# A change to a kernel

A Trainium2 kernel in Tile. Each change is traced through the code before it is run; then its result is given, and at the end why.

## The inputs

From the reference program:

~~~python
D_MODEL = 1024
BATCH = 1
SEQ = 512
DEPTH = 2
GRID_W = 64
CTX_LEN = 256
BLOCK_Q = 128
ROPE_THETA = 10000.0
EPS = 1e-6
NEG_INF = -1e30
N_BRANCH = 4
BRANCH_W = D_MODEL // N_BRANCH
HEAD_DIM = 64
A_HEADS = BRANCH_W // HEAD_DIM
A_Q_RANK = D_MODEL // 4
A_KV_RANK = D_MODEL // 8
A_NOPE = 64
A_ROPE = 32
A_V = BRANCH_W // A_HEADS
B_HEADS = BRANCH_W // HEAD_DIM
B_KV_HEADS = 2
WINDOW = 128
C_HEADS = BRANCH_W // HEAD_DIM
NA_KH = 8
NA_KW = 16
NA_QROWS = BLOCK_Q // GRID_W
D_HEADS = BRANCH_W // HEAD_DIM
D_KV_HEADS = 2
A_COLS = A_Q_RANK + A_KV_RANK + A_ROPE
B_COLS = (B_HEADS + 2 * B_KV_HEADS) * HEAD_DIM
C_COLS = 3 * C_HEADS * HEAD_DIM
D_COLS = (D_HEADS + 2 * D_KV_HEADS) * HEAD_DIM
IN_COLS = A_COLS + B_COLS + C_COLS + D_COLS
N_GROUPS = 4
EXPERTS_PER_GROUP = 8
N_EXPERTS = N_GROUPS * EXPERTS_PER_GROUP
TOP_K_IN_GROUP = 2
EXPERT_FF = D_MODEL // 4
MOE_BLOCK = 128
kernel_name = 'hybrid_gated_mixers_hier_moe_dit'
_drawn_inputs = setup_inputs
def setup_inputs(seed: int = 0) -> dict:
    key = jax.random.key(seed)
    keys = iter(jax.random.split(key, 40))
    L, D = DEPTH, D_MODEL
    def normal(shape, std=1.0):
        return std * jax.random.normal(next(keys), shape, jnp.float32)
    def dense(shape, fan_in, gain=1.0):
        return normal(shape, gain * fan_in ** -0.5)
    def norm_gain(shape):
        return 1.0 + normal(shape, 0.01)
    return {
        'x': normal((BATCH, SEQ, D)),
        'c': normal((BATCH, D)),
        'ctx': normal((BATCH, CTX_LEN, D)),
        'c_ctx': normal((D,)),
        'w_mod': dense((L, D, 6 * D), D, 0.5),
        'b_mod': normal((L, 6 * D), 0.01),
        'g_norm_mix': norm_gain((L, D)),
        'w_in': dense((L, D, IN_COLS), D),
        'g_q_a': norm_gain((L, A_Q_RANK)),
        'w_q_b': dense((L, A_Q_RANK, A_HEADS * (A_NOPE + A_ROPE)), A_Q_RANK),
        'g_kv_a': norm_gain((L, A_KV_RANK)),
        'w_kv_b': dense((L, A_KV_RANK, A_HEADS * (A_NOPE + A_V)), A_KV_RANK),
        'sink_b': normal((L, B_HEADS), 0.5),
        'rpb_c': normal((L, C_HEADS, 2 * NA_KH - 1, 2 * NA_KW - 1), 0.1),
        'g_q_d': norm_gain((L, HEAD_DIM)),
        'g_k_d': norm_gain((L, HEAD_DIM)),
        'w_gate': dense((L, N_BRANCH, D, D), D),
        'b_gate': normal((L, N_BRANCH, D), 0.01),
        'w_branch': dense((L, N_BRANCH, BRANCH_W, D), BRANCH_W),
        'w_out': dense((L, D, D), D),
        'g_norm_ffn': norm_gain((L, D)),
        'w_group': dense((L, D, N_GROUPS), D),
        'b_group': normal((L, N_GROUPS), 0.01),
        'w_router': dense((L, D, N_EXPERTS), D),
        'b_router': normal((L, N_EXPERTS), 0.01),
        'w_ff1': dense((L, N_EXPERTS, D, EXPERT_FF), D),
        'w_ff3': dense((L, N_EXPERTS, D, EXPERT_FF), D),
        'w_ff2': dense((L, N_EXPERTS, EXPERT_FF, D), EXPERT_FF),
        'g_final': norm_gain((D,)),
    }
def setup_inputs(seed=0):
    import zlib
    import numpy as np
    out = dict(_drawn_inputs(seed))
    spreads = {}
    factors = {'b_mod': 3.255,
     'g_norm_mix': 8.0,
     'g_q_a': 8.0,
     'g_kv_a': 8.0,
     'sink_b': 8.0,
     'rpb_c': 8.0,
     'g_q_d': 8.0,
     'g_k_d': 8.0,
     'b_gate': 8.0,
     'g_norm_ffn': 3.826,
     'b_group': 4.387,
     'b_router': 5.921,
     'g_final': 5.482}
    for name, (base, spread) in spreads.items():
        noise = np.random.default_rng([zlib.crc32(name.encode()), seed]).standard_normal(out[name].shape)
        drawn = base * np.exp(spread * noise) if base else spread * noise
        out[name] = jnp.asarray(drawn.astype(out[name].dtype))
    for name, factor in factors.items():
        out[name] = (out[name] * factor).astype(out[name].dtype)
    return out
~~~

## The kernel

This version passes the check below. Parts that the changes do not touch are left out, as marked.

~~~python
import math
from contextlib import ExitStack, nullcontext
import numpy as np
import concourse.bass as bass
import concourse.tile as tile
from concourse import mybir
F32 = mybir.dt.float32
F32R = mybir.dt.float32r
BF = mybir.dt.bfloat16
I32 = mybir.dt.int32
AF = mybir.ActivationFunctionType
ALU = mybir.AluOpType
# ... lines 13 to 121 left out
        self.gen, self.deps, self.lat, self.slots, self.need = gen, deps, lat, slots, need
        self.on, self.done, self.t, self.ready = False, False, 0.0, 0.0
# ... lines 124 to 146 left out
        it.on = True
# ... lines 148 to 153 left out
        for cls, after in self.used:
# ... lines 155 to 200 left out
class Build:
# ... lines 202 to 204 left out
    def slot(self, dt=F32, name="slot"):
        if self.fl:
            self.fl.free -= 1
        return self.slots.tile([128, SLOT], dt, name=name, tag="slot", bufs=NSLOT)
# ... lines 209 to 224 left out
        return self.slots.tile([128, SLOT], dt, name=name, tag="gslot", bufs=NGSLOT)
# ... lines 226 to 281 left out
            self.slots = E(tc.tile_pool(name="slots", bufs=1))
# ... lines 283 to 495 left out
    def nop(self, give=0, fn=None):
# ... lines 497 to 1180 left out
    def route(self, t0, n, lt, last):
# ... lines 1182 to 1186 left out
        rev, rev4 = (self.tk[:, None, 0:m].to_broadcast([128, n, m]) for m in (32, 4))
        gm, gd, gx, gi = sm("gm", n), sm("gd", n, 4), sm("gx", n, 4), sm("gi", n)
        V.tensor_reduce(gm, g, axis=AX.X, op=ALU.max)
        V.tensor_tensor(gd, g, bc(gm, 4), op=ALU.subtract)
        ge, gw = sm("ge", n, 4), sm("gw", n)
        nc.scalar.activation(ge, gd, AF.Exp)
        V.scalar_tensor_tensor(gx, gd, 0.0, rev4, op0=ALU.is_equal, op1=ALU.mult)
        V.tensor_reduce(gi, gx, axis=AX.X, op=ALU.max)
        V.tensor_tensor(gx, rev4, bc(gi, 4), op=ALU.not_equal)
        I, v = sm("I", 2, n), sm("v", 2, n)
        rt = self.gslot(name="rt")[:, :128 * n].rearrange("p (k n e) -> p k n e", k=4, n=n)
        em, c, oh = rt[:, 0], rt[:, 1], rt[:, 2:4]
        for i in range(n):
            q = lambda ap: ap[:, i].rearrange("p (a b) -> p a b", a=4)
            V.scalar_tensor_tensor(q(em), gx[:, i, :, None].to_broadcast([128, 4, 8]), -BIG, q(e), op0=ALU.mult, op1=ALU.add)
        for k in range(2):
            V.tensor_reduce(v[:, k], em, axis=AX.X, op=ALU.max)
            V.tensor_tensor(c, em, bc(v[:, k], 32), op=ALU.is_equal)
            V.tensor_tensor(c, c, rev, op=ALU.mult)
            V.tensor_reduce(I[:, k], c, axis=AX.X, op=ALU.max)
            V.tensor_tensor(oh[:, k], rev, bc(I[:, k], 32), op=ALU.is_equal)
            if k == 0:
                V.scalar_tensor_tensor(em, oh[:, 0], -BIG, em, op0=ALU.mult, op1=ALU.add)
        M = self.sm.tile([128, n, 32], BF, name="M", tag="M", bufs=2)
        V.tensor_tensor(M, oh[:, 0], oh[:, 1], op=ALU.add)
        self.M += [M[:, i] for i in range(n)]
        ex, den = sm("ex", n), sm("den", n)
        V.tensor_tensor(ex, v[:, 1], v[:, 0], op=ALU.subtract)
        nc.scalar.activation(ex, ex, AF.Exp)
        yield self.LT["route"], ("bk",)
        ps = self.bank()
        f.use("bk", self.LT["tps"])
        pv = ps[:, :32 * n].rearrange("p (n e) -> p n e", n=n)
        for i in range(n):
            for j in range(t0 + i):
                self.mat(pv[:, i], self.oneb, self.M[j], start=j == 0, stop=False)
            self.mat(pv[:, i], self.trib, M[:, i], start=t0 + i == 0, stop=True)
        if t0 == 0:
            self.jobs = self.experts()
        jobs = self.jobs
        if last:
            pc = self.bank()
            f.use("bk", self.LT["tps"])
            for j, m in enumerate(self.M):
                self.mat(pc[:, :32], self.oneb, m, start=j == 0, stop=j == len(self.M) - 1)
        with self.tc.manual_schedule(engines={mybir.EngineType.DVE}) if last else nullcontext():
            V.scalar_tensor_tensor(self.R[:, t0:t0 + n], M, -1000.0, pv, op0=ALU.mult, op1=ALU.add)
            jobs[0].prep(t0, n)
            if last:
                self.xg = [self.sm.tile([128, D], F32, name="xg", tag="rows", bufs=3) for i in range(2)]
                for x in self.xg:
                    nc.gpsimd.memset(x, 0.0)
                self.nx = 0
                yield self.LT["rank"], ("bk",)
                jobs[0].index()
                jobs[0].fetch()
                self.overflow_count(pc[:, :32])
            jobs[1].prep(t0, n)
            if last:
                yield 0.0, ("bk",)
                jobs[1].index()
        V.tensor_reduce(gw, ge, axis=AX.X, op=ALU.add)
        V.reciprocal(gw, gw)
        V.tensor_scalar(den, ex, 1.0, None, op0=ALU.add)
        V.reciprocal(den, den)
        w = sm("w", 2, n)
        V.scalar_tensor_tensor(w[:, 0], den, 0.5, gw, op0=ALU.mult, op1=ALU.mult)
        V.tensor_tensor(w[:, 1], w[:, 0], ex, op=ALU.mult)
        for k in range(2):
            V.tensor_tensor(oh[:, k], oh[:, k], bc(w[:, k], 32), op=ALU.mult)
        W = oh[:, 0]
        V.tensor_tensor(W, W, oh[:, 1], op=ALU.add)
        for i in range(3):
            q = self.wp[:, t0:t0 + n, i]
            nc.scalar.activation(q, W, AF.Copy)
            if i < 2:
                V.tensor_tensor(W, W, q, op=ALU.subtract)
    def moe(self):
        nc, l = self.nc, self.l
        ng = 2 if self.wc else 1
# ... lines 1267 to 1281 stand in the diff
        if self.stop == 10 * l + 5:
            return
        return self.combine()
    def experts(self):
        l = self.l
        parts = [(p, z, i) for p in range(16) for i in range(6) for z in range(2)]
        W = {}
        def load(n):
            while len(W) < n:
                p, z, i = parts[len(W)]
                W[p, z, i] = self.expert(l * NE + 16 * z + p, i)
        def weights(p):
            load(max(PRE[l], 12 * p + 12))
            return lambda z, i: W[p, z, i]
        self.preload = lambda: load(PRE[l])
        return [Pair(self, p, lambda p=p: weights(p)) for p in range(16)]
    def pairs(self, jobs):
        prev, (xT, a) = None, self.turned(jobs[0].xg, 2)
        jobs[2].prep()
        for step in a:
            step()
        for p, job in enumerate(jobs):
            g = []
            if p + 2 < len(jobs):
                g = [jobs[p + 2].find]
            if p + 3 < len(jobs):
                jobs[p + 3].prep()
            W = job.weights()
            if p + 1 == len(jobs) and self.l < NL - 1:
                self.mix = self.mix_rows(self.l + 1)
                self.start(self.l + 1)
            h, t, y = self.products(W, xT)
            c = [lambda i=i, pv=prev: self.add(i, 128, *pv) for i in range(self.nt)] if prev else []
            xT, a = self.turned(jobs[p + 1].xg, 2) if p + 1 < len(jobs) else (None, [])
            steps = dict(h=h, c=c, a=a, t=[t], g=g)
            for key in MORDER[self.l].split():
                if steps[key]:
                    steps[key].pop(0)()
            prev = self.result(y(), job, 128)
        for i in range(self.nt):
            x = self.slot(name="x")
            self.add(i, 128, *prev, x)
            self.x1[i] = x
    def gather(self, ix, n):
        nc = self.nc
        if n == 128:
            xg = self.xg[self.nx % 2]
            self.nx += 1
        else:
            xg = self.gslot(name="xge")
            nc.gpsimd.memset(xg, 0.0)
        nc.gpsimd.indirect_dma_start(out=xg[:n], out_offset=None, in_=self.h2d,
                                     in_offset=bass.IndirectOffsetOnAxis(ap=ix[:n, 0:1], axis=0),
                                     bounds_check=self.nt * 128 - 1, oob_is_err=False)
        return xg
    def turned(self, xg, nz):
        nc = self.nc
        s = slice(0, 64 * nz)
        xT = self.gslot(name="xT").rearrange("p (k n) -> p k n", k=8)
        def step(q):
            tp = self.bank().rearrange("p (k n) -> p k n", k=4)
            for i in range(4):
                nc.tensor.transpose(tp[:, i, s], xg[s, (4 * q + i) * 128:(4 * q + i + 1) * 128], self.ident[s, s])
            nc.scalar.activation(xT[:, 4 * q:4 * q + 4, s], tp[:, :, s], AF.Copy)
        return lambda k, z: xT[:, k, 64 * z:64 * z + 64], [lambda q=q: step(q) for q in range(2)]
    def expert(self, e, i):
        w = self.slot(name="e%d" % i)
        src = self.a["w13"][e, :, i * SLOT:(i + 1) * SLOT] if i < 4 else self.a["w2"][e, :, (i - 4) * SLOT:(i - 3) * SLOT]
        self.nc.sync.dma_start(w, src)
        return w
    def overflow_count(self, cnt):
        nc = self.nc
        V = nc.vector
        over = self.gslot(name="over")[:, :352].rearrange("p (e n) -> p e n", e=32)
        V.tensor_tensor(over, cnt[:, :, None].to_broadcast([128, 32, 11]),
                        self.tk[:, None, 96:107].to_broadcast([128, 32, 11]), op=ALU.is_gt)
        no = self.sm.tile([128, 1], F32, name="nof", tag="nof")
        V.tensor_reduce(no, over.rearrange("p e n -> p (e n)"), axis=AX.X, op=ALU.add)
        self.nover = self.sm.tile([128, 1], I32, name="nover", tag="nover")
        V.tensor_copy(self.nover, no)
    def overflow_list(self):
        nc = self.nc
        V = nc.vector
        sm = lambda shape, nm, dt=F32: self.sm.tile(shape, dt, name=nm, tag=nm)
        io = self.iota[0:32]
        ps = self.bank()
        for j, M in enumerate(self.M):
            nc.tensor.matmul(ps[0:32, 0:64], M, self.oneb[:, 0:64], start=j == 0, stop=j == len(self.M) - 1)
        cnt = sm([32, 1], "cnt")
        V.tensor_copy(cnt, ps[0:32, 0:1])
        F = sm([32, 11], "ovF")
        V.tensor_scalar(F, io[:, 40:51], cnt, None, op0=ALU.is_lt)
        nb = sm([32, 1], "nb")
        V.tensor_reduce(nb, F, axis=AX.X, op=ALU.add)
        nbb = sm([32, 64], "nbb", BF)
        V.tensor_copy(nbb, nb.to_broadcast([32, 64]))
        ps = self.bank()
        nc.tensor.matmul(ps[0:32, 0:64], self.trib[0:32, 0:32], nbb, start=True, stop=True)
        J = sm([32, 11], "ovJ")
        V.tensor_scalar(J, io[:, 1:12], ps[0:32, 0:1], None, op0=ALU.add)
        V.tensor_tensor(J, J, F, op=ALU.mult)
        has = self.gslot(name="has")[0:32, 0:264].rearrange("p (a b) -> p a b", a=24)
        V.tensor_tensor(has, J[:, None, :].to_broadcast([32, 24, 11]),
                        io[:, 1:25, None].to_broadcast([32, 24, 11]), op=ALU.is_equal)
        val = sm([32, 3, 24], "ovv")
        V.tensor_reduce(val[:, 2], has, axis=AX.X, op=ALU.max)
        V.tensor_tensor(has, has, io[:, None, 1:12].to_broadcast([32, 24, 11]), op=ALU.mult)
        V.tensor_reduce(val[:, 1], has, axis=AX.X, op=ALU.add)
        V.tensor_scalar(val[:, 0], val[:, 2], self.iota[0:32, 38:39], None, op0=ALU.mult)
        valb = sm([32, 72], "ovvb", BF)
        V.tensor_copy(valb, val.rearrange("p a b -> p (a b)"))
        ps = self.bank()
        nc.tensor.matmul(ps[:, 0:72], self.oneb[0:32, :], valb, start=True, stop=True)
        self.LE, self.LR = sm([128, 26], "LE"), sm([128, 26], "LR")
        V.memset(self.LE, 0.0)
        V.memset(self.LR, 12.0)
        V.tensor_copy(self.LE[:, :24], ps[:, 0:24])
        V.tensor_scalar(self.LR[:, :24], ps[:, 48:72], -12.0, 12.0, op0=ALU.mult, op1=ALU.add)
        V.tensor_tensor(self.LR[:, :24], self.LR[:, :24], ps[:, 24:48], op=ALU.add)
    def extra(self, le, lr):
        job = Pair(self, None, None, le, lr, 1)
        job.prep()
        job.find()
        xT, steps = self.turned(job.xg, 1)
        for step in steps:
            step()
        h, t, y = self.products(job.weights(), xT, 1)
        for step in h + [t]:
            step()
        r = self.result(y(), job, 64)
# ... lines 1412 to 1448 left out
    def result(self, Y, job, n):
# ... lines 1450 to 1452 left out
        tok, con = job.tok, job.con
# ... lines 1454 to 1461 left out
        for h in range(2):
            c = slice(h * 512, (h + 1) * 512)
            V.scalar_tensor_tensor(y[s, c], Y[h][s, :], job.w[s], G[s, c], op0=ALU.mult, op1=ALU.mult)
# ... lines 1465 to 1489 left out
class Pair:
# ... lines 1491 to 1497 left out
            self.at = b.sm.tile([128, nt, 2, 64], BF, name="at", tag="at", bufs=2)
        at = self.at
# ... lines 1500 to 1537 left out
    def owners(self):
        b, nz, n, nc = self.b, self.nz, 64 * self.nz, self.b.nc
        V = nc.vector
        ps = b.bank()
        for t in range(b.nt):
            nc.tensor.matmul(ps[:n, 0:3 * nz], self.at[:, t, :nz].rearrange("p z s -> p (z s)"), self.wx[:, t],
                             start=t == 0, stop=t == b.nt - 1)
        self.w = b.sm.tile([128, 1], F32, name="w", tag="w", bufs=4)
        for z in range(nz):
            sl = slice(64 * z, 64 * z + 64)
            V.tensor_reduce(self.w[sl], ps[sl, z:3 * nz:nz], axis=AX.X, op=ALU.add)
        self.con = []
        if b.wc:
            for i, op in enumerate((ALU.is_lt, ALU.is_gt)):
                c = b.sm.tile([128, 1], F32, name="con", tag="con", bufs=8)
                V.tensor_scalar(c[:n], self.tok[:n], SEQ - 0.5, None, op0=op)
                self.con.append(c)
    def fetch(self):
        self.xg = self.b.gather(self.ix, 64 * self.nz)
    def find(self):
        self.index()
        self.fetch()
        self.owners()
# ... lines 1561 to 1563 left out
        b, nc = self.b, self.b.nc
        V = nc.vector
        w13 = b.a["w13"].rearrange("e p (i n) -> (e p i) n", i=4)
        w2 = b.a["w2"].rearrange("e p (i n) -> (e p i) n", i=2)
        rows, W = [], {}
        for z in range(self.nz):
            row = b.sm.tile([128, 1], F32, name="wrow", tag="wrow", bufs=2)
            V.tensor_scalar(row, self.er[:, 0, z:z + 1], 128.0, float(b.l * NE * 128), op0=ALU.mult, op1=ALU.add)
            V.tensor_tensor(row, row, b.iota[:, 38:39], op=ALU.add)
            rows.append(row)
        def load(z, i):
            if (z, i) not in W:
                wi = b.sm.tile([128, 1], I32, name="wi", tag="wi", bufs=6)
                V.tensor_scalar(wi, rows[z], 4.0 if i < 4 else 2.0, float(i % 4), op0=ALU.mult, op1=ALU.add)
                if self.nz == 1 and i >= 2:
                    w = W[z, i] = W[z, i - 2]
                else:
                    w = W[z, i] = b.slot(name="e%d" % i)
                nc.gpsimd.indirect_dma_start(out=w, out_offset=None, in_=w13 if i < 4 else w2,
                                             in_offset=bass.IndirectOffsetOnAxis(ap=wi, axis=0))
            return W[z, i]
        if self.nz == 2:
            for i in range(6):
                for z in range(2):
                    load(z, i)
        return load
class Half:
    def __init__(self, b, kind):
        self.b, self.kind = b, kind
    def alloc(self, part):
        b, kind = self.b, self.kind
        s = lambda nm: b.slot(F32R, nm)
        h2 = lambda ap: ap.rearrange("p (h n) -> p h n", h=2)
        h1 = lambda ap: ap.rearrange("p (h n) -> p h n", h=1)
        if "v" in part and not hasattr(self, "V"):
            self.V = b.sm.tile([128, 6, 64 if kind == "g" else 128], F32, name="V", tag="V", bufs=NV)
        if "q" in part:
            sq, self.sc = h2(s("sq")), s("sc")
            self._q = [sq, h2(self.sc[:, 0:512])]
            if kind == "a":
                self.sd = s("sd")
                self._qr = [h2(s("qr")), h2(self.sd[:, 512:1024])]
        if "k" in part:
            sc = self.sc
            if kind == "g":
                sk = s("sk")
                self._k = [[h1(sk[:, 0:512]), h1(sc[:, 512:768])], [h1(sk[:, 512:1024]), h1(sc[:, 768:1024])]]
            else:
                kh, kl = s("kh"), s("kl")
                sd = self.sd if kind == "a" else s("sd")
                self._k = [[h2(kh), h2(sc[:, 512:1024])], [h2(kl), h2(sd[:, 0:512])]]
    def _tok(self, pair, t0, n):
        return pair[0][:, :, t0:t0 + n] if t0 < 512 else pair[1][:, :, t0 - 512:t0 - 512 + n]
    def q(self, t0, n):
        return self._tok(self._q, t0, n)
    def qr(self, t0, n):
        return self._tok(self._qr, t0, n)
    def k(self, hl, t0, n):
        return self._tok(self._k[hl], t0, n)
    def kh(self, hl, j, t0, n):
        return self.k(hl, t0, n)[:, j if self.kind != "g" else 0]
    def v(self, j, t):
        return self.V[:, t, 0:64] if self.kind == "g" else self.V[:, t, 64 * j:64 * j + 64]
NSLOT = 30
QS = 8
QM = False
H2L = True
H2P = ()
RB = ((3, 3), (2, 2))
POOLP = (0, 1, 2, 3, 4, 5)
MORDER = ("h h h c h c h h c h c h g a a c t c", "h h h c h h c h h h g a a c t c")
NAHEAD, POOLN, NG = 2, (1, 2, 3, 4, 5), 6
NGSLOT = 6
NPT = 6
NP = 3
NV = 2
NT1 = 8
NT2 = 3
GE = False
UPOOL = (3,)
# ... lines 1644 to 1650 stand in the diff
          Tc=800.0, pt=268.0, pv=1000.0, oacc=479.0, gacc=900.0, merge=3000.0, th=8000.0, mod=1500.0,
          load=6000.0, x=1980.0, h2=536.0, h2T=1725.0, x1=1100.0, x2=1200.0, rank=800.0, route=5250.0),
      dict(row=180.0, rows=3000.0, norm=3900.0, evac=2000.0, bacc=1950.0, bt=1320.0, dacc=2860.0, dt=3600.0, lacc=2000.0, lt=3887.0, uacc=1500.0,
          ut=2200.0, kacc=1148.0, kt=1300.0, cacc=3750.0, vacc=1050.0, tps=1800.0, tps2=2588.0, S=5850.0, Sb=500.0, T=5100.0,
          Tc=800.0, pt=383.0, pv=1690.0, oacc=479.0, gacc=900.0, merge=3000.0, th=4800.0, mod=1500.0,
          load=6000.0, x=1980.0, h2=536.0, h2T=1984.0, x1=1100.0, x2=1200.0, rank=800.0, route=9450.0))
def kernel(**inputs):
    import concourse.bacc as _bacc
    import concourse.tile as _tile
    from concourse.bass_utils import run_bass_kernel_spmd as _run
    nc = _bacc.Bacc("TRN2", target_bir_lowering=False, num_devices=1)
    arrays, aps = {}, {}
    for name, v in prep(**{k: np.asarray(v) for k, v in inputs.items()}).items():
        v = np.ascontiguousarray(v)
        arrays[f"in_{name}_dram"] = v
        aps[name] = nc.dram_tensor(f"in_{name}_dram", v.shape, mybir.dt.from_np(v.dtype), kind="ExternalInput").ap()
    out = nc.dram_tensor("out_0_dram", (1, SEQ, D), F32, kind="ExternalOutput").ap()
    with _tile.TileContext(nc) as tc:
        Build(tc, aps, out).run()
    r = _run(nc, [arrays], core_ids=[0])
    return r.results[0]["out_0_dram"]
~~~

## The check

Each version is built for the chip and then run in the instruction-level simulator with its race detector on. The run must end, and the outputs must be finite and agree with the reference within bounds. A version can fail by a data race, a semaphore race, a deadlock, NaN or inf, wrong values, a read of memory that it has not written, or a refusal by the build. The simulator fills memory that was never written with NaN and refuses most reads of bytes that still belong to an earlier tile. Tile gives a tile its slot at its first write; tiles of one tag take their slots in the order in which the code first writes them, while other ready work may be reordered; a deadlock over slots is found when the kernel is built. The race detector takes semaphore waits and drains, with what follows from them, as order. Queue order serves between TensorE's matmuls and transposes, except in the row-tile case below; on another engine it does not order a compute instruction's write after an earlier compute instruction's read, whatever the distance. It also counts as data races, when nothing orders them, two engines on one PSUM bank and 32-partition quadrant, reads included; two matmuls from different row tiles of one tiling mode into one bank and quadrant; and two Pool instructions in which different Q7 cores both read or both write the same 16 partitions, the cores being counted from each operand's start partition. A wait on an engine's compute instruction covers its earlier compute instructions. Most reads of SBUF or PSUM bytes last written under another tensor's name are refused, padding included.

## Change 1, to the kernel above

~~~diff
--- before.py
+++ after.py
@@ -1267,15 +1267,16 @@
         self.gt2 = [self.row_tile("gt2", 5, r) for r in range(ng)]
         self.preload()
         jobs = self.jobs
-        for job in jobs[:2]:
-            job.owners()
-        self.overflow_list()
         first = 2 if l == 0 else 0
         n = nc.values_load(self.nover[0:1, 0:1], min_val=0, max_val=24)
         with self.tc.For_i(first, n, 1) as j:
+            self.overflow_list()
             self.extra(self.LE[:, bass.ds(j, 1)], self.LR[:, bass.ds(j, 1)])
         jobs[1].fetch()
+        for job in jobs[:2]:
+            job.owners()
         if l == 0:
+            self.overflow_list()
             jobs = jobs[:PEX] + [Pair(self, None, None, self.LE[:, 0:2], self.LR[:, 0:2])] + jobs[PEX:]
         with self.tc.manual_schedule(engines={mybir.EngineType.PE}):
             self.pairs(jobs)
@@ -1644,7 +1645,7 @@
 FILL = (0.8, 0.4)
 WINDOW = 80
 ORDER = (1, 0, 2, 3)
-PEX = 2
+PEX = 3
 PRE = (26, 26)
 LT = (dict(row=300.0, rows=3000.0, norm=3000.0, evac=2000.0, bacc=1300.0, bt=2200.0, dacc=5148.0, dt=3600.0, lacc=2000.0, lt=2990.0, uacc=1500.0,
           ut=2200.0, kacc=1350.0, kt=1300.0, cacc=3750.0, vacc=1050.0, tps=1800.0, tps2=1208.0, S=4500.0, Sb=500.0, T=5100.0,
~~~

### Trace

1. The hunks, in diff order.
 - `moe`, before the loop: `owners()` for `jobs[:2]` and one `overflow_list()` go away. They touch tags `at`, `w`, `con`, `gslot` ("has"), the small overflow tags `LE`/`LR`, and PSUM banks.
 - Loop body: `self.overflow_list()` now runs before `self.extra(...)`.
 - After the loop: `owners()` for `jobs[:2]` follows `jobs[1].fetch()`.
 - Layer 0 only: a second `overflow_list()` comes before the extra `Pair` is built.
 - `PEX` goes from 2 to 3, so the layer 0 overflow pair sits at list index 3.

2. Is `self.LE` set before `self.LE[:, bass.ds(j, 1)]` reads it? In the body, `overflow_list()` is a statement ahead of the call, so `self.LE, self.LR = sm(...)` runs first. `V.memset(self.LE, 0.0)` and the copies write all 26 columns. In layer 0, the `Pair` built from `self.LE[:, 0:2]` gets the tile made after the loop, written unconditionally even if the loop runs no trips. Layer 1 has no reader outside the loop. Names close.

3. Are the values the same on each trip? `overflow_list` reads `self.M`, `self.oneb`, `self.trib` and `self.iota`. The printed body code writes none of them, so trips j = 2, 3, ..., n-1 recompute the same list. Column j still selects block j. Only time is added.

4. Which `at` tiles are live on loop entry? `route` calls `jobs[0].prep(t0, n)` and `jobs[1].prep(t0, n)`. The printed line in `Pair` is `self.at = b.sm.tile([128, nt, 2, 64], BF, name="at", tag="at", bufs=2)`. Two pairs prepared means both slots of the tag are taken: slot 0 by `jobs[0].at`, slot 1 by `jobs[1].at`.

5. Who reads them last? `index()` reads are not printed, but `owners` is: `nc.tensor.matmul(ps[:n, 0:3 * nz], self.at[:, t, :nz]..., self.wx[:, t], ...)`. A slot is free only after all accessors of its tile. Before the change, both `owners()` calls stood ahead of `For_i`, so both slots could be released before the loop. Now these matmuls stand after it.

6. Does the loop body need an `at` slot? `extra` builds `Pair(self, None, None, le, lr, 1)`, then calls `job.prep()` and `job.find()`. `find` calls `self.owners()`, which reads `self.at[:, t, :nz]` with nz = 1. So this pair also needs its own `at`, and the only printed assignment is the one with tag `at` and bufs 2. The condition around it is left out. It has to hold for this fresh object unless an unseen branch sets `self.at` otherwise; the printed `at = self.at` follows for every caller.

7. First body trip by hand. Tile 1 = `jobs[0].at`, held until `jobs[0].owners()`. Tile 2 = `jobs[1].at`, held until `jobs[1].owners()`. Tile 3 = the extra pair's `at`, whose first write asks for a slot and finds 2 of 2 held. The release of tile 1 depends on matmuls placed after `For_i`. Can the scheduler pull those ahead? The loop body is a control-flow block; each `owners()` first writes a PSUM bank (`ps = b.bank()`), and the body's `overflow_list()` first writes banks ahead of it in the code, so by the order of first writes within a tag `owners()` stays behind the loop. The body waits for a release behind the loop, and the release waits for the loop to end. This is a cycle, independent of `n`, since the body is built regardless of the trip count.

8. Other tags. Two `w` tiles from `jobs[:2]` plus the extra pair's one stay within bufs 4. `jobs[1].fetch()` still follows the loop and writes the second of `self.xg`; the extra pair uses `xge` from `gslot`. The "has" tile is a temporary consumed within `overflow_list`, so it can release its `gslot`.

9. `PEX` = 3: `pairs` preps list index 2 up front and index 3 at p = 0, then finds it at p = 1, with `LE` long since written. `weights(2)` loads up to 36 parts before the overflow pair asks for its 12 slots. At p = 2 the preloaded pair's weights come first, in order; with `NSLOT` 30, earlier pairs' slots free as their products finish. No reordering of needs appears there.

10. Weighing: steps 2, 3, 8 and 9 show no wrong value or stale read. Step 7 is met on every schedule, when slots are assigned at build: the third `at` tile has no slot because both holders are last read behind the loop. The forecast is a deadlock over slots of tag `at`, with the unprinted condition of `prep` as the remaining doubt.

Verdict before the run: it deadlocks (chance of passing: 6 in 100).

### Result

The version deadlocked.

~~~text
DeadlockException: Deadlock detected!
Tile at_10181 (needed by I-10131, BassTileLoopBlock from kernel.py::1272) is waiting for a slot of tag 'at' (without tag= or offset=, a tile's tag is its name) of pool 'sn0' (bufs=2); all of that tag's slots are held by at_9790, at_9792.
If the tiles on a line above must be live at the same time, raise bufs= for their tag or give some of them another tag.
  line 1669, in kernel: with _tile.TileContext(nc) as tc:
~~~

## Trying a fix

Step 7 found it: at_9790 and at_9792 are the tiles of `jobs[0]` and `jobs[1]`, and at_10181 is the extra pair's inside the loop block. One slot freed before `For_i` suffices, so only `jobs[0].owners()` returns there, without spending more SBUF.

~~~diff
--- before.py
+++ after.py
@@ -1268,4 +1268,5 @@
         self.preload()
         jobs = self.jobs
+        jobs[0].owners()
         first = 2 if l == 0 else 0
         n = nc.values_load(self.nover[0:1, 0:1], min_val=0, max_val=24)
@@ -1274,6 +1275,5 @@
             self.extra(self.LE[:, bass.ds(j, 1)], self.LR[:, bass.ds(j, 1)])
         jobs[1].fetch()
-        for job in jobs[:2]:
-            job.owners()
+        jobs[1].owners()
         if l == 0:
             self.overflow_list()
~~~

The extra pair's `at` takes the slot of `jobs[0]`, whose last reader now precedes the loop; `jobs[1].at` may stay held. Three `w` tiles fit in bufs=4, and any six `con` tiles fit in 8. After the loop, `jobs[2].prep()` takes the freed slot. The remaining risk is a second fault hidden so far, in the overflow list inside the loop or in `PEX = 3`; neither shows one in the printed lines. Chance of passing: 83 in 100.

The patched version passed the check.

The run confirms that one slot freed before `For_i` is enough, as the check met no second fault with both `overflow_list()` calls and `PEX = 3` kept; the patched version was not run on a chip. The patch cures the cycle and gives up half of one move: `jobs[0].owners()` stands ahead of the loop again. Raising bufs=2 of `at` would keep the whole move, if SBUF has room; no run tested that.

## Why change 1 failed

The message shows it: the loop block waits as one unit for a slot, so a tile written ahead of it and still to be read behind it, by a reader that the scheduler cannot pull ahead, keeps its slot throughout, and a tag from which the body takes a new tile needs a slot to spare.

Before the change, both `owners()` calls ahead of `For_i` ended those reads, so the pair built in `extra` found a free slot of `at`. One such call ahead of the loop gives the same protection to a body that takes one `at` tile. The trip count plays no part.

On a chip. The build stops while the instructions are being ordered, so no program exists and nothing reaches a chip.

The trace in hindsight. Steps 4, 5 and 7 decided it: two slots held, a third `at` asked for inside the loop, and the releasing reads behind it.

Step 6 rested on the left-out condition in front of `self.at`; the message settles that the loop block does need an `at` tile.

Step 9's judgement on slot order rested partly on unprinted lines; the patched version keeps `PEX = 3` and both `overflow_list()` calls and passes.

To carry over. When the last reader of a tile is moved across a `For_i`, count the slots of that tile's tag, adding those the loop body takes through its helpers (here `extra` to `prep`): tiles written ahead of the loop and still to be read behind it, by readers that the scheduler cannot pull ahead, keep their slots throughout it.
